# A change to a kernel

A Trainium2 kernel in Tile. Each change is traced through the code before it is run; then its result is given, and at the end why.

## The inputs

From the reference program:

~~~python
D_MODEL = 1024
BATCH = 1
SEQ = 2048
DEPTH = 1
CTX_LEN = 256
GRID_W = 64
HEAD_SIZE = 64
N_HEADS_A = 16
WIDTH_A = N_HEADS_A * HEAD_SIZE
WIDTH_B = D_MODEL
CONV_K = 31
LORA_W = 64
LORA_A = 64
RWKV_COLS = 3 * WIDTH_A + 2 * LORA_W + 2 * LORA_A
IN_COLS = RWKV_COLS + WIDTH_A + 2 * WIDTH_B + WIDTH_B + 2 * D_MODEL
MOD_COLS = 3 * D_MODEL
NORM_EPS = 1e-6
LNX_EPS = 64e-5
LN_EPS = 1e-5
kernel_name = 'bidir_rwkv7_conformer_hybrid_dit'
_first_inputs = setup_inputs
_narrow_inputs = setup_inputs
~~~

The reference program's inputs, by name, type and shape:

~~~text
x: float32 [1, 2048, 1024]
c: float32 [1, 1024]
ctx: float32 [1, 256, 1024]
c_ctx: float32 [1024]
norm_w: float32 [1, 1024]
w_mod: float32 [1, 1024, 3072]
b_mod: float32 [1, 3072]
w_in: float32 [1, 1024, 9472]
mu_shift: float32 [1, 3328]
w0: float32 [1, 2, 1024]
w2: float32 [1, 2, 64, 1024]
a0: float32 [1, 2, 1024]
a2: float32 [1, 2, 64, 1024]
k_k: float32 [1, 1024]
k_a: float32 [1, 1024]
r_k: float32 [1, 16, 64]
lnx_w: float32 [1, 1024]
lnx_b: float32 [1, 1024]
conv_w: float32 [1, 31, 1024]
conv_b: float32 [1, 1024]
cln_w: float32 [1, 1024]
cln_b: float32 [1, 1024]
w_proj_a: float32 [1, 1024, 1024]
w_proj_b: float32 [1, 1024, 1024]
w_out: float32 [1, 1024, 1024]
final_norm_w: float32 [1024]
~~~

## The kernel

This version passes the check below. Parts that the changes do not touch are left out, as marked.

~~~python
import math
from contextlib import ExitStack
import concourse.bass as bass
import concourse.tile as tile
from concourse import mybir
from concourse._compat import with_exitstack
from concourse.masks import make_identity
F32 = mybir.dt.float32
F16 = mybir.dt.float16
I32 = mybir.dt.int32
AF = mybir.ActivationFunctionType
ALU = mybir.AluOpType
PSUM = bass.MemoryType.PSUM
DRAM = bass.MemoryType.DRAM
P = 128
NK = 8
D = 1024
TC = 256
TL = 2048
T = TC + TL
L = 64
NCH = T // L
NPAIR = 8
LAM = -math.exp(-0.5)
GRID_W = 64
CONV_K = 31
HALO = CONV_K // 2
LNX_EPS = 64e-5
LN_EPS = 1e-5
NORM_EPS = 1e-6
SEGS = [(0, 256)] + [(TC + 512 * i, 512) for i in range(4)]
C_MU, C_W0, C_A0, C_KK, C_KA, C_RK, C_LW, C_LB, C_CB, C_CLW, C_CLB, C_NW, C_BM, C_CW = (
    0, 26, 42, 58, 66, 74, 82, 90, 98, 106, 114, 122, 130, 154)
NPP = 154 + 31 * 8
NEARLY = 21
NCV = 2.6
TFL = (2, 1, 2, 3)
GF = 8
NCF = 3
WB2 = 3
NSUB = 24
PST = 2
TPC = 8
FSI = (1, 2, 3, 4)
FEND = 0.845
# ... lines 46 to 49 left out
SDV = (0, 1)
SXB = 4
G0 = (0,0,2,2)
NWB = 6
NGB = 2
@with_exitstack
def kernel_body(ctx, tc, x, xT, cc, pp, w_in, w_mod, w_lora, w_pa, w_pb, w_out, fnw, bmg, out):
    nc = tc.nc
    V, S, G, PE = nc.vector, nc.scalar, nc.gpsimd, nc.tensor
    def pool(stk, name, bufs, side="left", psum=False):
        kw = dict(space=PSUM) if psum else dict(side=side)
        return stk.enter_context(tc.tile_pool(name=name, bufs=bufs, reuse_waits="tile", **kw))
    cp = ctx.enter_context(tc.tile_pool(name="cp", bufs=1))
    dr = ctx.enter_context(tc.tile_pool(name="dr", bufs=1, space=DRAM))
    bkD = [dr.tile([P, 2, NCH, 2, L], F32, name=f"bkD{p}") for p in range(NPAIR)]
    arD = [dr.tile([P, 2, NCH, 2, L], F32, name=f"arD{p}") for p in range(NPAIR)]
    vD = [dr.tile([P, 2, T], F32, name=f"vD{p}") for p in range(NPAIR)]
    boD = [dr.tile([P, TL], F32, name=f"boD{p}") for p in range(NPAIR)]
    gaD = [dr.tile([P, TL], F32, name=f"gaD{p}") for p in range(NPAIR)]
    maD = [dr.tile([P, TL], F32, name=f"maD{p}") for p in range(NPAIR)]
    yaD = [dr.tile([P, TL], F32, name=f"yaD{p}") for p in range(NPAIR)]
    mbD = [dr.tile([P, TL], F32, name=f"mbD{p}") for p in range(NPAIR)]
    zcD = [dr.tile([P, TL], F32, name=f"zcD{p}") for p in range(NPAIR)]
    gbD = [dr.tile([P, TL], F32, name=f"gbD{p}") for p in range(NPAIR)]
    mgD = [dr.tile([P, TL], F32, name=f"mgD{p}") for p in range(NPAIR)]
    TA = [dr.tile([P, 2, NCH, 32], F32, name=f"TA{p}") for p in range(NPAIR)]
    TB = [dr.tile([2, 32, 2, NCH, 32], F32, name=f"TB{p}") for p in range(NPAIR)]
    cuD = [[dr.tile([P, 32, 32], F32, name=f"cu{a}{b}") for b in range(2)] for a in range(2)]
    wpD = [[dr.tile([P, NK, D], F16, name=f"wp{m}{j}") for j in range(2)] for m in range(2)]
    grD = dr.tile([D], F32, name="grD")
    loD = dr.tile([P, 4, T], F16, name="loD")
    ident = cp.tile([P, P], F32, name="ident")
    make_identity(nc, ident)
    ones = cp.tile([P, P], F32, name="ones")
    G.memset(ones, 1.0)
    bones = cp.tile([P, P], F32, name="bones")
# ... lines 86 to 88 left out
    cen = cp.tile([P, P], F32, name="cen")
    V.scalar_tensor_tensor(cen, bones, -1.0 / 64, ident, op0=ALU.mult, op1=ALU.add)
    msk = cp.tile([P, 2, P], F32, name="msk")
# ... lines 92 to 99 left out
    par = cp.tile([P, NPP], F32, name="par")
    nc.sync.dma_start(par, pp)
    hpar = cp.tile([P, 58], F32, name="hpar")
    V.tensor_scalar(hpar, par[:, 0:58], 0.5, None, op0=ALU.mult)
    omu = cp.tile([P, 26], F32, name="omu")
    V.tensor_scalar(omu, par[:, C_MU:C_MU + 26], -1.0, 1.0, op0=ALU.mult, op1=ALU.add)
    hka = cp.tile([P, 8], F32, name="hka")
    V.tensor_scalar(hka, par[:, C_KA:C_KA + 8], 0.5, None, op0=ALU.mult)
    oka = cp.tile([P, 8], F32, name="oka")
    V.tensor_scalar(oka, hka, -1.0, 1.0, op0=ALU.mult, op1=ALU.add)
    hkk = cp.tile([P, 8], F32, name="hkk")
    V.tensor_scalar(hkk, par[:, C_KK:C_KK + 8], 0.5, None, op0=ALU.mult)
    hcl = cp.tile([P, 16], F32, name="hcl")
    V.tensor_scalar(hcl, par[:, C_CLW:C_CLW + 16], 0.5, None, op0=ALU.mult)
    eps = cp.tile([P, 3], F32, name="eps")
# ... lines 115 to 117 left out
    mk32 = cp.tile([P, 1, 32], F32, name="mk32")
# ... lines 119 to 122 left out
    PL = cp.tile([P, NPAIR, 2, NCH], F32, name="PL")
    mod = cp.tile([P, 16, 2], F32, name="mod")
    modA = cp.tile([P, 8, 2], F32, name="modA")
    smask = cp.tile([P, 4], F32, name="smask")
    G.memset(smask, 1.0)
    i4 = cp.tile([P, P], F32, name="i4")
# ... lines 129 to 131 left out
    smask2 = cp.tile([P, 2], F32, name="smask2")
# ... lines 133 to 136 left out
    def pow2(pool, src, n):
        f = pool.tile([P, n], F32, name="p2f", bufs=2)
        V.tensor_scalar(f, src, 1e-30, 1e30, op0=ALU.max, op1=ALU.min)
        t = pool.tile([P, n], I32, name="p2t", bufs=2)
        V.tensor_scalar(t, f.bitcast(I32), 1, None, op0=ALU.logical_shift_right)
        V.tensor_scalar(t, t, 0x1FC00000, None, op0=ALU.add)
        V.tensor_scalar(t, t, 0x7F800000, None, op0=ALU.bitwise_and)
        t2 = pool.tile([P, n], I32, name="p2x", bufs=2)
        V.tensor_scalar(t2, t, 0x7F800000, None, op0=ALU.bitwise_xor)
        sc = pool.tile([P, 2 * n], F32, name="p2s", bufs=8)
        V.tensor_scalar(sc[:, 0:n], t2.bitcast(F32), 2.0 ** 13, None, op0=ALU.mult)
        V.tensor_scalar(sc[:, n:2 * n], t.bitcast(F32), 2.0 ** -14, None, op0=ALU.mult)
        return sc
    def load_w1(src, wp, wbufs):
        wf = wp.tile([P, NK, P], F32, name="wf", bufs=1)
        nc.sync.dma_start(wf, src)
        ss = wp.tile([P, 1], F32, name="wss", bufs=2)
        if wp is wp1:
            jk = wp.tile([P, NK, P], F16, name="wjk", bufs=1)
        else:
            jk = fp.tile([P, NK, P], F16, name="wjk", tag="f5", bufs=4)
        S.activation(jk, wf, AF.Square, accum_out=ss)
        return wf, wbufs, ss
    def load_w2(st, wp, pspool, tag):
        wf, wbufs, ss = st
        gt = "g" if wp is wp1 and wbufs == NGB else ""
        hi = wp.tile([P, NK, P], F16, name="whi", tag="whi" + gt, bufs=wbufs)
        lo = wp.tile([P, NK, P], F16, name="wlo", tag="wlo" + gt, bufs=wbufs)
        pf = pspool.tile([P, 512], F32, name="pf2", tag=tag)
        PE.matmul(pf[:, 0:1], ones, ss, start=True, stop=True)
        sc = pow2(wp, pf[:, 0:1], 1)
        S.activation(hi, wf, AF.Copy, scale=sc[:, 0:1])
        V.scalar_tensor_tensor(lo, wf, sc[:, 0:1], hi, op0=ALU.mult, op1=ALU.subtract)
        return hi, lo, sc[:, 1:2]
    def load_w(src, wp, pspool, tag, wbufs):
        return load_w2(load_w1(src, wp, wbufs), wp, pspool, tag)
    def mm3(ps, whi, wlo, xhi, xlo):
        for k in range(NK):
            PE.matmul(ps, whi[:, k, :], xhi(k), start=(k == 0), stop=False)
            PE.matmul(ps, whi[:, k, :], xlo(k), start=False, stop=False)
            PE.matmul(ps, wlo[:, k, :], xhi(k), start=False, stop=(k == NK - 1))
    sh_ = ctx.enter_context(ExitStack())
    hp = pool(sh_, "hp", 1)
    hH = hp.tile([P, NK, TL], F16, name="hH")
    hL = hp.tile([P, NK, TL], F16, name="hL")
    cs = cp.tile([P, NK, 2], F32, name="cs")
    hsc = cp.tile([P, 2], F32, name="hsc")
    lsc = cp.tile([P, 5], F32, name="lsc")
    wpU = [cp.tile([P, NK], F32, name=f"wpU{m}") for m in range(2)]
    s1 = ctx.enter_context(ExitStack())
    hc = pool(s1, "hc", 1, "right")
    hHc = hc.tile([P, NK, TC], F16, name="hHc")
    hLc = hc.tile([P, NK, TC], F16, name="hLc")
    wp1 = pool(s1, "wp1", 1)
    p1 = pool(s1, "p1", 1)
    psg = pool(s1, "psg", 3, psum=True)
    psk = pool(s1, "psk", 1, psum=True)
    s0 = ctx.enter_context(ExitStack())
    p0 = pool(s0, "p0", 2)
    ps0 = pool(s0, "ps0", 2, psum=True)
    nc.sync.dma_start(cs, cc)
    ct0 = p0.tile([P, NK, 2], F32, name="ct0", bufs=1)
# ... lines 199 to 202 left out
    def load_x(si):
        t0, w = SEGS[si]
        xts[si] = p0.tile([P, NK, 512], F32, name="xt", tag="xt", bufs=2)
        for k in range(0, NK, 4):
            nc.sync.dma_start(xts[si][:, k:k + 4, :w], xT[:, k:k + 4, t0:t0 + w])
    def stats(si):
        t0, w = SEGS[si]
        pq = ps0.tile([P, 512], F32, name="pq")
        acc = None
        for k in range(NK):
            sq = p0.tile([P, 512], F32, name="sq", tag="sx", bufs=SXB)
# ... lines 214 to 222 left out
        rs = p0.tile([P, 512], F32, name="rs")
# ... lines 224 to 226 left out
    def make_h(si):
        t0, w = SEGS[si]
        j = 1 if si == 0 else 0
        xt, rs = xts.pop(si), rss.pop(si)
        dh = hHc if si == 0 else hH[:, :, t0 - TC:t0 - TC + w]
        dl = hLc if si == 0 else hL[:, :, t0 - TC:t0 - TC + w]
        for k in range(NK):
            xs = p0.tile([P, 512], F32, name="xs", tag="sx", bufs=SXB)
            V.scalar_tensor_tensor(xs[:, :w], xt[:, k, :w], mA[:, k, j:j + 1], rs[:, :w], op0=ALU.mult, op1=ALU.mult)
            S.activation(dh[:, k, :], xs[:, :w], AF.Identity, bias=mS[:, k, j:j + 1])
            V.scalar_tensor_tensor(dl[:, k, :], xs[:, :w], mS[:, k, j:j + 1], dh[:, k, :], op0=ALU.add, op1=ALU.subtract)
    load_x(0)
    pmo = ps0.tile([P, 32], F32, name="pmo", bufs=1)
    mrows = []
    def mod_cols():
        nb, mrow = mrows.pop(0)
        for t in range(4):
            PE.matmul(pmo[:, 8 * nb + 2 * t:8 * nb + 2 * t + 2], mrow[:, t * P:(t + 1) * P], ident[0:2, 0:2], start=True, stop=True)
    for nb in range(4):
        pm = ps0.tile([2, 512], F32, name="pm", tag="pq")
# ... lines 247 to 252 left out
        mrow = p0.tile([2, 512], F32, name="mrow", tag="mrow", bufs=2)
# ... lines 254 to 267 left out
    hb = p0.tile([P, NK, 2], F32, name="hb", bufs=1)
    hs_ = p0.tile([P, 3], F32, name="hs_", bufs=1)
# ... lines 270 to 272 left out
    pq = ps0.tile([P, 512], F32, name="pq")
    PE.matmul(pq[:, 0:1], ones, hs_[:, 2:3], start=True, stop=True)
    V.tensor_copy(hsc, pow2(p0, pq[:, 0:1], 1))
    mA = p0.tile([P, NK, 2], F32, name="mA", bufs=1)
    mS = p0.tile([P, NK, 2], F32, name="mS", bufs=1)
# ... lines 278 to 280 left out
    def load_gate(nb):
        wg = p0.tile([P, NK, 512], F32, name="xt", tag="xt", bufs=2)
        for k in range(0, NK, 4):
            nc.sync.dma_start(wg[:, k:k + 4, :], w_mod[nb, :, k:k + 4, :])
        gws.append(wg)
    def gate_row():
        for nb in range(2):
            pm = ps0.tile([2, 512], F32, name="pm", tag="pq")
            for k in range(NK):
                PE.matmul(pm, cs[:, k, :], gws[nb][:, k, :], start=(k == 0), stop=(k == 7))
            gsl = slice(nb * 512, nb * 512 + 512)
            mrow = p0.tile([2, 512], F32, name="mrow", tag="mrow", bufs=2)
            V.tensor_copy(mrow, pm)
            brow = p0.tile([2, 512], F32, name="brow", tag="mrow", bufs=2)
            nc.sync.dma_start(brow[0:1, :], bmg[gsl].unsqueeze(0))
            V.tensor_tensor(mrow[0:1, :], mrow[0:1, :], brow[0:1, :], op=ALU.add)
            nc.sync.dma_start(grD[gsl].unsqueeze(0), mrow[0:1, :])
    def gemm(wt, t0, w, pool, tag):
        ps = pool.tile([P, 512], F32, name="pg", tag=tag)
        if t0 == 0:
            mm3(ps[:, :w], wt[0], wt[1], lambda k: hHc[:, k, :], lambda k: hLc[:, k, :])
        else:
            mm3(ps[:, :w], wt[0], wt[1], lambda k: hH[:, k, t0 - TC:t0 - TC + w], lambda k: hL[:, k, t0 - TC:t0 - TC + w])
        return ps[:, :w]
    def gemm_parts(wt, t0, ps, nsub):
        o = t0 - TC
        mms = [(k, a, b) for k in range(NK) for a, b in ((0, hH), (0, hL), (1, hH))]
        for m, (k, a, b) in enumerate(mms):
            PE.matmul(ps, wt[a][:, k, :], b[:, k, o:o + 512], start=(m == 0), stop=(m == 23))
            if (m + 1) % (24 // nsub) == 0 and m < 23:
                yield
    def unscale(wt, f, pool, bufs=8):
        un = pool.tile([P, 1], F32, name="un", bufs=bufs)
        V.tensor_scalar(un, wt[2], hsc[:, 1:2], f, op0=ALU.mult, op1=ALU.mult)
        return un
    smk = p1.tile([P, 8, L + 1], F16, name="smk")
    G.memset(smk, 1.0)
    G.memset(smk[:, :, L:L + 1], 0.0)
    smb = p1.tile([P, 8, L + 1], F16, name="smb")
    G.memset(smb, 1.0)
    G.memset(smb[:, :, 0:1], 0.0)
    def tt():
        return pt.tile([P, 8, L + 1], F32, name="tt", tag="t", bufs=8)
    def t5():
        return tt().rearrange("p c l -> p (c l)")[:, 0:512]
    def load_cols(cts):
        ws = []
        for ct in cts:
            wt = load_w(w_in[ct], wp1, psk, "k", NWB)
            un = unscale(wt, 1.0, wp1)
            ws.append((wt, un, ct))
        return ws
    def project(ws, raws, si):
        t0, w = SEGS[si]
        raw = p1.tile([P, 3, 512], F32, name="raw", tag="raw", bufs=2)
        for a, (wt, un, ct) in enumerate(ws):
            pg = gemm(wt, t0, w, psg, "pg")
            S.activation(raw[:, a, :w], pg, AF.Copy, scale=un)
        ed = p1.tile([P, 3, 64], F32, name="ed", bufs=1)
        if 1 <= si <= 3:
            G.tensor_copy(ed[:, :len(ws), :], raw[:, :len(ws), w - 64:w])
        raws[si] = (raw, ed)
    def mix(ws, raws, si):
# ... lines 344 to 347 left out
        for a, (wt, un, ct) in enumerate(ws):
            M = p1.tile([P, 512], F32, name="M", tag="M", bufs=6)
            S.activation(M[:, :w], raw[:, a, :w], AF.Copy, scale=omu[:, ct:ct + 1])
            Ms.append(M)
        sh = p1.tile([P, 3, 512], F32, name="sh", tag="sh", bufs=1)
# ... lines 353 to 372 left out
        for a, (wt, un, ct) in enumerate(ws):
            V.scalar_tensor_tensor(Ms[a][:, :w], sh[:, a, :w], par[:, C_MU + ct:C_MU + ct + 1], Ms[a][:, :w], op0=ALU.mult, op1=ALU.add)
        return Ms
    def use_lora(si, Ms):
        t0, w = SEGS[si]
        S.activation(Ms[0][:, :w], Ms[0][:, :w], AF.Tanh)
        lx = p0.tile([P, 2, 2, 512], F16, name="lx", bufs=1)
        ss = p0.tile([P, 1], F32, name="lss", bufs=2)
        S.activation(lx[:, 0, 0, :w], Ms[1][:, :w], AF.Square, accum_out=ss)
        pf = psk.tile([P, 512], F32, name="pfl", tag="k")
        PE.matmul(pf[:, 0:1], ones, ss, start=True, stop=True)
        sc = pow2(p0, pf[:, 0:1], 1)
# ... lines 385 to 391 left out
    def new_units():
        Asb = pt.tile([P, 32, 32], F32, name="Asb", bufs=1)
        A21 = pt.tile([P, 32, 32], F32, name="A21", bufs=1)
        return Asb, A21
    later = []
    def invert(Asb, A21, stores):
        AU = pt.tile([P, 32, 32], F32, name="AU", tag="AU", bufs=1)
        V.transpose(AU.rearrange("p s t -> p t s"), Asb.rearrange("p u t -> p t u"))
        X = pt.tile([P, 32, 32], F32, name="X", bufs=1)
        G.memset(X, 0.0)
        G.memset(X.rearrange("p s t -> p (s t)")[:, ::33], 1.0)
        tmp = pt.tile([P, 256], F32, name="tmp", bufs=1)
# ... lines 404 to 409 left out
        DF = pt.tile([P, 32, 32], F32, name="DF", tag="AU", bufs=1)
        V.transpose(DF.rearrange("p u s -> p s u"), X)
        later.append(lambda: invert2(Asb, A21, DF, stores))
    def invert2(Asb, A21, DF, stores):
        for half in range(2):
            us = slice(16 * half, 16 * half + 16)
            pf = psF.tile([P, 16, 32], F32, name="pf")
# ... lines 417 to 423 left out
            pf = psF.tile([P, 16, 32], F32, name="pf")
# ... lines 425 to 435 left out
    def products(si, p, t0, w, kM, rM, kkh, w2a2, units, ubase):
# ... lines 437 to 440 left out
        lt = pt.tile([P, 4, 512], F16, name="lt", bufs=1)
        nc.sync.dma_start(lt[:, :, :w], loD[:, :, t0:t0 + w])
        wlh, wll, uw, wsc = w2a2
        ua = pt.tile([P, 1], F32, name="ua", bufs=2)
        V.tensor_tensor(ua, wsc, lsc[:, SEGS.index((t0, w)):SEGS.index((t0, w)) + 1], op=ALU.mult)
        def lora(ps, q):
            PE.matmul(ps, wlh[:, q, :], lt[:, q, :w], start=True, stop=False)
            PE.matmul(ps, wll[0:64, q, :], lt[0:64, q, :w], start=False, stop=True)
        Asb, A21 = units
        sgs, Eis, tas, kds, bks, ars = [], [], [], [], [], []
        for d in range(2):
            ca = d * 8 + p
            pw = psw.tile([P, 512], F32, name="pw")
# ... lines 454 to 465 left out
        for d in range(2):
            ca = d * 8 + p
            pa = psw.tile([P, 512], F32, name="pa", tag="pw")
# ... lines 469 to 477 left out
        for d in range(2):
# ... lines 479 to 490 left out
            bk = pt.tile([P, 8, 2, L], F32, name="bk")
            ar = pt.tile([P, 8, 2, L], F32, name="ar")
# ... lines 493 to 505 left out
            pA = psA.tile([P, 8, 64], F32, name="pA")
# ... lines 507 to 521 left out
            if d == 0 and t0 > 0:
                V.scalar_tensor_tensor(kd, rM, par[:, C_RK + p:C_RK + p + 1], kd, op0=ALU.mult, op1=ALU.mult)
                pb = psk.tile([P, 512], F32, name="pb", tag="k")
# ... lines 525 to 530 left out
    def use_pair(p, si, Ms):
        t0, w = SEGS[si]
        if si == 0:
            wlf = t5().rearrange("p (q c) -> p q c", q=4)
            nc.sync.dma_start(wlf, w_lora[p])
            wlh = pt.tile([P, 4, P], F16, name="wlh", bufs=1)
            wll = pt.tile([P, 4, P], F16, name="wll", bufs=1)
            ss = pt.tile([P, 1], F32, name="wlss", bufs=1)
            S.activation(wlh, wlf, AF.Square, accum_out=ss)
            pf = psk.tile([P, 512], F32, name="pfw", tag="k")
            PE.matmul(pf[:, 0:1], ones, ss, start=True, stop=True)
            sc = pow2(pt, pf[:, 0:1], 1)
            S.activation(wlh, wlf, AF.Copy, scale=sc[:, 0:1])
            V.scalar_tensor_tensor(wll, wlf, sc[:, 0:1], wlh, op0=ALU.mult, op1=ALU.subtract)
            uw = pt.tile([P, 2], F32, name="uw", bufs=1)
# ... lines 546 to 554 left out
        pk = psk.tile([P, 512], F32, name="pk", tag="k")
# ... lines 556 to 589 left out
        if si % 2 == 0:
            b = si // 2 - 1
            invert(*cur["u"], [(p, 0, 4 + 16 * b, 16, 0), (p, 1, 4 + 16 * (1 - b), 16, 16)])
    gdst = dict(ga=(26, gaD), ma=(58, maD), gb=(50, gbD), mb=(66, mbD))
    def gate_unit(nm, ct, wt, un, i, psp, tag, tile, nsub=1):
        dst = gdst[nm][1]
        pg = psp.tile([P, 512], F32, name="pg", tag=tag)
        yield from gemm_parts(wt, TC + 512 * i, pg, nsub)
        tg = tile()
        S.activation(tg, pg, AF.Tanh, scale=un)
        if nm[0] == "g":
            gs = tile()
            S.activation(gs, pg, AF.Copy, scale=un)
            V.scalar_tensor_tensor(tg, tg, 1.0, gs, op0=ALU.add, op1=ALU.mult)
        else:
            V.tensor_scalar(tg, tg, 0.5, 0.5, op0=ALU.mult, op1=ALU.add)
        nc.sync.dma_start(dst[ct][:, 512 * i:512 * (i + 1)], tg)
    gates = [(nm, ct) for nm in ("ga", "gb", "mb", "ma") for ct in range(NK)]
    early, gates = gates[:NEARLY], gates[NEARLY:]
    def early_gen():
        nxt = None
        for n, (nm, ct) in enumerate(early):
            wt = nxt or load_w(w_in[gdst[nm][0] + ct], wp1, psk, "k", NGB)
            un = unscale(wt, 0.5, wp1)
            nxt = None
            for i in range(4):
                for _ in gate_unit(nm, ct, wt, un, i, psg, "pg", t0_ if s0_open else t5):
                    pass
                if i == 1 and n + 1 < len(early):
                    nm2, ct2 = early[n + 1]
                    nxt = load_w(w_in[gdst[nm2][0] + ct2], wp1, psk, "k", NGB)
                yield
    s0_open = [1]
    def t0_():
        return p0.tile([P, 512], F32, name="g0", tag="sx", bufs=SXB)
    pfill = early_gen()
    tail = []
    def fillpe(n=1):
        for _ in range(n):
            next(pfill, None)
    jobs = [((24, 25), use_lora)]
    for p in range(NPAIR):
        jobs.append(((8 + p, 16 + p, p), lambda si, Ms, p=p: use_pair(p, si, Ms)))
    ws_next = load_cols(jobs[0][0])
    pend = []
    for j, (cts, use) in enumerate(jobs):
# ... lines 636 to 661 left out
        if j == 0:
# ... lines 663 to 665 left out
            gate_row()
            s0.close()
            s0_open.clear()
            pt = pool(s1, "pt", 2)
            psw = pool(s1, "psw", 2, psum=True)
            psA = pool(s1, "psA", 1, psum=True)
            psF = pool(s1, "psF", 1, psum=True)
    tail.append(1)
    while later:
        fillpe(TFL[0])
        later.pop(0)()
    for f, r_, w_, i_ in pend:
        f(i_, mix(w_, r_, i_))
        while later:
            fillpe(TFL[3])
            later.pop(0)()
    for _ in pfill:
        pass
    s1.close()
    NSTEP = NPAIR * 9
    sf = ctx.enter_context(ExitStack())
    pG = pool(ctx, "pG", 2, psum=True)
    sb = ctx.enter_context(ExitStack())
    b1 = pool(sb, "b1", 1, "right")
    bp = pool(sb, "bp", 2, "right")
    wp2 = pool(sf, "wp2", 1)
    fp = pool(sf, "fp", 2)
    zps = ctx.enter_context(ExitStack())
    zp = pool(zps, "zp", 2, "right")
    pX = pool(sb, "pX", 2, psum=True)
    pS = pool(sb, "pS", 2, psum=True)
    pC = pool(sb, "pC", 2, psum=True)
    NTT = 3
    Tt = [b1.tile([P, 2, 2, 4, 2, 32], F32, name=f"Tt{i}") for i in range(NTT)]
    for t in Tt:
        G.memset(t, 0.0)
    Sc = [[b1.tile([P, 64], F32, name=f"Sc{d}{i}") for i in range(2)] for d in range(2)]
    Sb = [[b1.tile([P, P], F32, name=f"Sb{d}{i}") for i in range(2)] for d in range(2)]
# ... lines 704 to 706 left out
    st = {}
    def prep(g):
        p, s = divmod(g, 9)
        ks = slice(4 * s, 4 * s + 4)
        bk = bp.tile([P, 2, 4, P], F32, name="bk")
        nc.sync.dma_start(bk, bkD[p][:, :, ks].rearrange("p d c i l -> p d c (i l)"))
        ar = bp.tile([P, 2, 4, P], F32, name="ar")
        nc.sync.dma_start(ar, arD[p][:, :, ks].rearrange("p d c i l -> p d c (i l)"))
        vv = bp.tile([P, 2, 256], F32, name="vv")
        nc.sync.dma_start(vv, vD[p][:, :, 256 * s:256 * s + 256])
        nq = 64 if s == 0 else P
# ... lines 718 to 725 left out
        sc = bp.tile([P, 2, 4, 2, P], F32, name="sc")
        BK = bp.tile([P, 2, 4, P], F32, name="BK")
        UV = bp.tile([P, 2, 4, P], F32, name="UV")
        G.memset(UV[0:64], 0.0)
        yield
        for d in range(2):
            pb = pC.tile([P, 4, P], F32, name="pbk", tag="pC")
# ... lines 733 to 736 left out
            pv = pC.tile([P, 4, P], F32, name="pvt", tag="pC")
# ... lines 738 to 741 left out
            ps = [pC.tile([P, 4, P], F32, name="psc", tag="pC") for _ in range(2)]
# ... lines 743 to 750 left out
        st[g] = dict(ar=ar, sc=sc, BK=BK, UV=UV)
    ys = {}
    def readout(p, i):
        y = ys.pop(i)
        sl = slice(512 * i, 512 * (i + 1))
        bo = bp.tile([P, 512], F32, name="bo", bufs=1)
        nc.sync.dma_start(bo, boD[p][:, sl])
        vn = bp.tile([P, 512], F32, name="vn", bufs=1)
        nc.sync.dma_start(vn, vD[p][:, 0, TC + 512 * i:TC + 512 * (i + 1)])
        ga = bp.tile([P, 512], F32, name="ga", bufs=1)
        nc.sync.dma_start(ga, gaD[p][:, sl])
        sq = bp.tile([P, 512], F32, name="sqy", bufs=1)
        S.activation(sq, y, AF.Square)
        pv = pC.tile([P, 512], F32, name="pv", tag="pC")
# ... lines 765 to 774 left out
    def chunk(p, k, e, t):
        c = k % 4
        ar, sc, BK, UV = e["ar"], e["sc"], e["BK"], e["UV"]
        px, xs, psy = [None] * 2, [None] * 2, [None] * 2
        for d in range(2):
            px[d] = pX.tile([P, 192], F32, name="px")
# ... lines 781 to 785 left out
        for d in range(2):
            xs[d] = bp.tile([P, 64], F32, name="xs", bufs=4)
# ... lines 788 to 794 left out
        for d in range(2):
            psy[d] = pS.tile([P, P], F32, name="psy")
        if k < NCH - 1:
            for d in range(2):
                for hs in H2:
                    PE.matmul(psy[d][hs, 0:64], BK[:, d, c, hs], UV[:, d, c, hs], start=True, stop=True)
                pre = bp.tile([P, 64], F32, name="pre", bufs=4)
# ... lines 802 to 806 left out
        if k >= 4:
            for d in range(2):
# ... lines 809 to 817 left out
                if k < 20:
                    if i not in ys:
                        ys[i] = bp.tile([P, 512], F32, name="y", tag="y", bufs=6)
# ... lines 821 to 824 left out
    def f5():
        return fp.tile([P, 512], F32, name="f5", tag="f5", bufs=4)
    def conv_gen(ct, z, cw):
        for i in range(4):
            acc = zp.tile([P, 512], F32, name="acc")
            S.activation(acc, z[:, 512 * i:512 * i + 512], AF.Identity, scale=cw[:, 0:1], bias=par[:, C_CB + ct:C_CB + ct + 1])
            for k in range(1, CONV_K):
                V.scalar_tensor_tensor(acc, z[:, k + 512 * i:k + 512 * i + 512], cw[:, k:k + 1], acc, op0=ALU.mult, op1=ALU.add)
                yield
            nc.sync.dma_start(zcD[ct][:, 512 * i:512 * i + 512], acc)
    def glu_tile(ct, wu, wg):
        unu = unscale(wu, 0.5, wp2)
        cw = zp.tile([P, CONV_K], F32, name="cw")
        V.tensor_scalar(cw, par[:, C_CW + CONV_K * ct:C_CW + CONV_K * (ct + 1)], unu, None, op0=ALU.mult)
        ung = unscale(wg, 0.5, wp2)
        z = zp.tile([P, TL + 2 * HALO], F32, name="z", bufs=2)
        G.memset(z[:, 0:HALO], 0.0)
        G.memset(z[:, HALO + TL:], 0.0)
        for i in range(4):
            pg = pG.tile([P, 512], F32, name="pg", tag="pG")
            yield from gemm_parts(wg, TC + 512 * i, pg, NSUB)
            tg = f5()
            S.activation(tg, pg, AF.Tanh, scale=ung)
            yield
            pu = pG.tile([P, 512], F32, name="pg", tag="pG")
            yield from gemm_parts(wu, TC + 512 * i, pu, NSUB)
            V.scalar_tensor_tensor(z[:, HALO + 512 * i:HALO + 512 * (i + 1)], tg, 1.0, pu, op0=ALU.add, op1=ALU.mult)
            yield
        convs.append(conv_gen(ct, z, cw))
    convs = []
    c_ = {}
    zqs = ctx.enter_context(ExitStack())
    def tile_list():
        gs = [(nm, c2, w_in[gdst[nm][0] + c2]) for nm, c2 in gates]
        for ct in range(NK):
            yield ("wu", ct, w_in[34 + ct])
            yield ("wg", ct, w_in[42 + ct])
            yield from gs[(ct * GF) // NK:((ct + 1) * GF) // NK]
        yield from gs[GF:]
    def fill_gen():
        tl = list(tile_list())
        prs = [(m, ct) for m in range(2) for ct in range(NK)]
        ng = len(gates)
        w1 = [load_w1(tl[0][2], wp2, WB2)]
        w2 = [load_w2(w1.pop(), wp2, pG, "pG")]
        w1.append(load_w1(tl[1][2], wp2, WB2))
        wu = None
        for n, (nm, ct, src) in enumerate(tl):
            wt = w2.pop(0)
            def second():
                if w1:
                    w2.append(load_w2(w1.pop(), wp2, pG, "pG"))
            def first():
                if n + 2 < len(tl):
                    w1.append(load_w1(tl[n + 2][2], wp2, WB2))
            def chore(pr):
                m, c2 = pr
                w1.append(load_w1((w_pb, w_pa)[m][c2], wp2, WB2))
                yield
                pt_ = load_w2(w1.pop(), wp2, pG, "pG")
                for j in range(2):
                    nc.sync.dma_start(wpD[m][j][:, c2, :], pt_[j].rearrange("p k c -> p (k c)"))
                V.tensor_copy(wpU[m][:, c2:c2 + 1], pt_[2])
            def ahead(npr):
                second()
                for _ in range(npr):
                    yield from chore(prs.pop(0))
                first()
                yield
            if nm == "wu":
                wu = wt
                for _ in ahead(0):
                    pass
                yield
                continue
            un = unscale(wt, 0.5, wp2)
            if nm == "wg":
                u = glu_tile(ct, wu, wt)
                ah = ahead(0)
            else:
                u = (y for i in range(4) for y in unit4(nm, ct, wt, un, i))
                ah = ahead(min(len(prs), -(-len(prs) // ng)))
                ng -= 1
            for m, _ in enumerate(u):
                if m + 1 in (NSUB, 2 * NSUB, 3 * NSUB):
                    next(ah, None)
                yield
            for _ in ah:
                pass
    def unit4(nm, ct, wt, un, i):
        yield from gate_unit(nm, ct, wt, un, i, pG, "pG", f5, NSUB)
        yield
    def filler():
        nrm, ncv, cred = None, 0, 0
        for _ in fill_gen():
            cred += NCV * 4 / NSUB
            while cred >= 1:
                cred -= 1
                if convs and next(convs[0], 1) == 1:
                    convs.pop(0)
                    ncv += 1
            if ncv == NK:
                if nrm is None:
                    zps.close()
                    c_["zq"] = pool(zqs, "zq", 1, "right")
                    nrm = conv_norm(0, f5)
# ... lines 931 to 941 left out
    def load_res(wpool, nm, m):
        w = (wpool.tile([P, NK, NK, P], F16, name=f"wH{nm}"), wpool.tile([P, NK, NK, P], F16, name=f"wL{nm}"), wpU[m])
        for q in range(4):
            for j in range(2):
                nc.sync.dma_start(w[j][:, 2 * q:2 * q + 2].rearrange("p c k e -> p c (k e)"), wpD[m][j][:, 2 * q:2 * q + 2, :])
        return w
    def split(xpool, cw_, psp, tag, src, tmp, nb=2):
        ss = cw_.tile([P, NK], F32, name="ss8")
# ... lines 950 to 953 left out
        s1_ = cw_.tile([P, 1], F32, name="s1_")
        V.tensor_reduce(s1_, ss, axis=mybir.AxisListType.X, op=ALU.add)
        pf = psp.tile([P, 512], F32, name="pfs", tag=tag)
        PE.matmul(pf[:, 0:1], ones, s1_, start=True, stop=True)
        sc = pow2(cw_, pf[:, 0:1], 1)
        hi = xpool.tile([P, NK, 512], F16, name="xhi", tag="xhi", bufs=nb)
        lo = xpool.tile([P, NK, 512], F16, name="xlo", tag="xlo", bufs=nb)
# ... lines 961 to 966 left out
    def proj(w, ct, x3, cw_, psp, tag):
        ps = psp.tile([P, 512], F32, name="pp", tag=tag)
        mm3(ps, w[0][:, ct], w[1][:, ct], lambda k: x3[0][:, k, :], lambda k: x3[1][:, k, :])
        un = cw_.tile([P, 1], F32, name="unp", bufs=4)
        V.tensor_tensor(un, w[2][:, ct:ct + 1], x3[2], op=ALU.mult)
        return ps, un
    def conv_norm(i, tmp):
        q1 = c_["zq"]
        sl = slice(512 * i, 512 * (i + 1))
        zc = q1.tile([P, NK, 512], F32, name="zc", bufs=1)
# ... lines 977 to 979 left out
        mu = q1.tile([P, 512], F32, name="muz", tag="muz", bufs=1)
# ... lines 981 to 985 left out
        pm = pG.tile([P, 512], F32, name="pmu", tag="pG")
        PE.matmul(pm, ones, mu, start=True, stop=True)
        S.activation(mu, pm, AF.Copy, scale=1.0 / D)
        qs = q1.tile([P, 512], F32, name="qsz", bufs=1)
# ... lines 990 to 999 left out
        pv = pG.tile([P, 512], F32, name="pva", tag="pG")
        PE.matmul(pv, ones, qs, start=True, stop=True)
        rs = q1.tile([P, 512], F32, name="rsz", tag="muz", bufs=1)
# ... lines 1003 to 1016 left out
    def conv_branch():
        with ExitStack() as stk:
            q0 = pool(stk, "q0", 1)
            q1 = pool(stk, "q1", 2)
            cw_ = pool(stk, "cw1", 2)
            def tmp():
                return cw_.tile([P, 512], F32, name="tc5", tag="tc", bufs=6)
            wb = load_res(q0, "b", 0)
            def norm_split(i):
                if i > 0:
                    yield from conv_norm(i, tmp)
                zc = c_["zc"]
                c_["x3"] = yield from split(q1, cw_, pG, "pG", lambda k: zc[:, k, :], tmp)
            nrm = norm_split(0)
            while next(nrm, 1) is None:
                next(nrm, None)
                yield
            for i in range(4):
                x3 = c_["x3"]
                nrm = norm_split(i + 1) if i < 3 else iter(())
                for ct in range(NK):
                    mb = tmp()
                    nc.sync.dma_start(mb, mbD[ct][:, 512 * i:512 * (i + 1)])
                    ps, un = proj(wb, ct, x3, cw_, pG, "pG")
                    V.scalar_tensor_tensor(mb, ps, un, mb, op0=ALU.mult, op1=ALU.mult)
                    nc.sync.dma_start(mgD[ct][:, 512 * i:512 * (i + 1)], mb)
                    for _ in range(3):
                        next(nrm, None)
                    yield
                for _ in nrm:
                    pass
        zqs.close()
        a0 = pool(ctx, "a0", 1)
        cw_ = pool(ctx, "cw2", 2)
        def tmp():
            return cw_.tile([P, 512], F32, name="tc5", tag="tc", bufs=6)
        wa = load_res(a0, "a", 1)
        c_.update(wa=wa, a0=a0, cw=cw_, tmp=tmp)
        while "ready" not in c_:
            yield
        yield from mix_split(ORDER[0])
        for ct in range(NK):
            mix_proj(ORDER[0], ct)
            yield
        yield from mix_split(ORDER[1])
        c_["first"] = True
    def mix_split(i):
        ya = c_["a0"].tile([P, NK, 512], F32, name="ya")
        for k in range(NK):
            nc.sync.dma_start(ya[:, k, :], yaD[k][:, 512 * i:512 * (i + 1)])
        yield
        c_["ya"] = yield from split(c_["a0"], c_["cw"], pG, "pG", lambda k: ya[:, k, :], c_["tmp"], 1)
    def mix_proj(i, ct):
        sl = slice(512 * i, 512 * (i + 1))
        if ct == 0:
            c_["mg"] = c_["a0"].tile([P, NK, 512], F32, name="mg")
        ma = c_["tmp"]()
        nc.sync.dma_start(ma, maD[ct][:, sl])
        mb = c_["tmp"]()
        nc.sync.dma_start(mb, mgD[ct][:, sl])
        ps, un = proj(c_["wa"], ct, c_["ya"], c_["cw"], pG, "pG")
        V.scalar_tensor_tensor(ma, ps, un, ma, op0=ALU.mult, op1=ALU.mult)
        V.tensor_tensor(c_["mg"][:, ct, :], mb, ma, op=ALU.add)
    ORDER = (1, 2, 0, 3)
    fill = filler()
    NF = (8 * NSUB + 1) * NK + 4 * NSUB * len(gates)
    NEND = int(TPC * 4 * NSTEP * FEND)
    cnt = dict(done=0, n=0)
    prv = [None]
    def tick():
        cnt["n"] += 1
        if prv[0] is not None and cnt["n"] % PST == 0:
            next(prv[0], None)
        want = min(cnt["n"] * NF // NEND, NF)
        while cnt["done"] < want:
            next(fill, None)
            cnt["done"] += 1
# ... lines 1094 to 1096 left out
    for g in range(NSTEP):
# ... lines 1098 to 1101 left out
        prv[0] = prep(g + 1) if g + 1 < NSTEP else None
        e = st.pop(g)
        for c in range(4):
            k = 4 * s + c
            chunk(p, k, e, Tt[g % NTT])
            tick()
            if cnt["n"] >= NEND and cb is None:
                for _ in fill:
                    pass
                sf.close()
                sh_.close()
                cb = conv_branch()
            if cb is not None:
                next(cb, None)
            if k == 27:
# ... lines 1117 to 1120 left out
            if k == 35:
                readout(p, 0)
                readout(p, 3)
        if prv[0] is not None:
            for _ in prv[0]:
                pass
    while "first" not in c_:
        next(cb, None)
    sb.close()
    c1 = pool(ctx, "c1", 1, "right")
    psc = pool(ctx, "psC", 5, psum=True)
    a0, cw_, tmp = c_["a0"], c_["cw"], c_["tmp"]
    fnb = c1.tile([P, D], F32, name="fnb")
    nc.sync.dma_start(fnb, fnw.partition_broadcast(P))
    grow = c1.tile([P, D], F32, name="grow")
    nc.sync.dma_start(grow, grD.partition_broadcast(P))
    wo = []
    def out_weights(nb):
        hs = slice(nb * 512, nb * 512 + 512)
        wof = c1.tile([P, NK, 512], F32, name="wof")
        nc.sync.dma_start(wof, w_out[:, :, hs])
        H = c1.tile([P, NK, 512], F16, name=f"woH{nb}")
        Lo = c1.tile([P, NK, 512], F16, name=f"woL{nb}")
        ss = cw_.tile([P, 1], F32, name="wss")
        yield
        S.activation(H, wof, AF.Square, accum_out=ss)
        yield
        pf = psc.tile([P, 512], F32, name="pfo", tag="pp")
        PE.matmul(pf[:, 0:1], ones, ss, start=True, stop=True)
        sc = c1.tile([P, 2], F32, name=f"wosc{nb}")
# ... lines 1151 to 1156 left out
    def out_rows(i, m3):
        for tt_ in range(4):
            r0 = 512 * i + 128 * tt_
            ts_ = slice(tt_ * 128, tt_ * 128 + 128)
            xr = c1.tile([P, D], F32, name="xr", bufs=2)
            nc.sync.dma_start(xr, x[r0:r0 + 128, :])
            o = c1.tile([P, D], F32, name="o", bufs=2)
            for nh in range(2):
                hs = slice(nh * 512, nh * 512 + 512)
                H, Lo, sc = wo[nh]
                uo = cw_.tile([P, 1], F32, name="uo")
                V.tensor_tensor(uo, m3[2], sc[:, 1:2], op=ALU.mult)
                po = psc.tile([P, 512], F32, name="po", tag="pp")
# ... lines 1170 to 1175 left out
            s2 = cw_.tile([P, 2], F32, name="s2")
# ... lines 1177 to 1181 left out
    def run(gen):
        try:
            while True:
                next(gen)
        except StopIteration as ex:
            return ex.value
    def both():
        yield from out_weights(0)
        yield from out_weights(1)
# ... lines 1191 to 1203 left out
_INS = ["x", "xT", "cc", "pp", "w_in", "w_mod", "w_lora", "w_pa", "w_pb", "w_out", "fnw", "bmg"]
def _layout(i):
    import numpy as np
    def cols(a, n):
        return np.asarray(a).reshape(n, 128).T
    def tiles(w, n):
        return np.asarray(w).reshape(8, 128, n, 128).transpose(2, 1, 0, 3)
# ... lines 1211 to 1225 left out
        "w_in": tiles(i["w_in"], 74),
        "w_mod": np.asarray(i["w_mod"]).reshape(8, 128, 6, 512).transpose(2, 1, 0, 3),
        "w_lora": lora,
        "w_pa": tiles(i["w_proj_a"], 8),
        "w_pb": tiles(i["w_proj_b"], 8),
# ... lines 1231 to 1234 left out
def kernel(**inputs):
# ... lines 1236 to 1241 left out
    for name in _INS:
        a = np.ascontiguousarray(lay[name])
        arrays[f"in_{name}_dram"] = a
        args.append(nc.dram_tensor(f"in_{name}_dram", a.shape, mybir.dt.from_np(a.dtype), kind="ExternalInput").ap())
    args.append(nc.dram_tensor("out_0_dram", (TL, D), F32, kind="ExternalOutput").ap())
# ... lines 1247 to 1251 left out
~~~

## The check

Each version is built for the chip and then run in the instruction-level simulator with its race detector on. The run must end, and the outputs must be finite and agree with the reference within bounds. A version can fail by a data race, a semaphore race, a deadlock, NaN or inf, wrong values, a read of memory that it has not written, or a refusal by the build. The simulator fills memory that was never written with NaN and refuses most reads of bytes that still belong to an earlier tile. Tile gives a tile its slot at its first write; tiles of one tag take their slots in the order in which the code first writes them, while other ready work may be reordered; a deadlock over slots is found when the kernel is built. The race detector takes semaphore waits and drains, with what follows from them, as order. Queue order serves between TensorE's matmuls and transposes, except in the row-tile case below; on another engine it does not order a compute instruction's write after an earlier compute instruction's read, whatever the distance. It also counts as data races, when nothing orders them, two engines on one PSUM bank and 32-partition quadrant, reads included; two matmuls from different row tiles of one tiling mode into one bank and quadrant; and two Pool instructions in which different Q7 cores both read or both write the same 16 partitions, the cores being counted from each operand's start partition. A wait on an engine's compute instruction covers its earlier compute instructions. Most reads of SBUF or PSUM bytes last written under another tensor's name are refused, padding included.

## Change 1, to the kernel above

~~~diff
--- before.py
+++ after.py
@@ -32,24 +32,25 @@
 C_MU, C_W0, C_A0, C_KK, C_KA, C_RK, C_LW, C_LB, C_CB, C_CLW, C_CLB, C_NW, C_BM, C_CW = (
     0, 26, 42, 58, 66, 74, 82, 90, 98, 106, 114, 122, 130, 154)
 NPP = 154 + 31 * 8
-NEARLY = 21
+NEARLY = 22
 NCV = 2.6
 TFL = (2, 1, 2, 3)
-GF = 8
+GF = 4
 NCF = 3
 WB2 = 3
 NSUB = 24
 PST = 2
 TPC = 8
 FSI = (1, 2, 3, 4)
-FEND = 0.845
+FEND = 0.84
 PF0 = 2
 PF1 = 9
 ST0 = 0
 ST1 = 1
 SDV = (0, 1)
 SXB = 4
-G0 = (0,0,2,2)
+G0 = (0, 1, 1, 2)
+GA = 1
 NWB = 6
 NGB = 2
 @with_exitstack
@@ -134,42 +135,41 @@
         V.tensor_reduce(smask2[:, m:m + 1], i4.rearrange("p (g m) -> p g m", m=2)[:, :, m], axis=mybir.AxisListType.X, op=ALU.add)
     V.tensor_scalar(smask, smask, -1.0, 1.0, op0=ALU.mult, op1=ALU.add)
     V.tensor_scalar(smask2, smask2, -1.0, 1.0, op0=ALU.mult, op1=ALU.add)
-    def pow2(pool, src, n):
-        f = pool.tile([P, n], F32, name="p2f", bufs=2)
+    def pow2(pool, src, n, bufs=8):
+        f = pool.tile([P, n], F32, name="p2f", bufs=1)
         V.tensor_scalar(f, src, 1e-30, 1e30, op0=ALU.max, op1=ALU.min)
-        t = pool.tile([P, n], I32, name="p2t", bufs=2)
+        t = pool.tile([P, n], I32, name="p2t", bufs=1)
         V.tensor_scalar(t, f.bitcast(I32), 1, None, op0=ALU.logical_shift_right)
         V.tensor_scalar(t, t, 0x1FC00000, None, op0=ALU.add)
         V.tensor_scalar(t, t, 0x7F800000, None, op0=ALU.bitwise_and)
-        t2 = pool.tile([P, n], I32, name="p2x", bufs=2)
+        t2 = pool.tile([P, n], I32, name="p2x", bufs=1)
         V.tensor_scalar(t2, t, 0x7F800000, None, op0=ALU.bitwise_xor)
-        sc = pool.tile([P, 2 * n], F32, name="p2s", bufs=8)
+        sc = pool.tile([P, 2 * n], F32, name="p2s", bufs=bufs)
         V.tensor_scalar(sc[:, 0:n], t2.bitcast(F32), 2.0 ** 13, None, op0=ALU.mult)
         V.tensor_scalar(sc[:, n:2 * n], t.bitcast(F32), 2.0 ** -14, None, op0=ALU.mult)
         return sc
-    def load_w1(src, wp, wbufs):
-        wf = wp.tile([P, NK, P], F32, name="wf", bufs=1)
+    def load_w1(src):
+        wf = wgp.tile([P, NK, P], F32, name="wf")
         nc.sync.dma_start(wf, src)
-        ss = wp.tile([P, 1], F32, name="wss", bufs=2)
-        if wp is wp1:
-            jk = wp.tile([P, NK, P], F16, name="wjk", bufs=1)
+        ss = wgp.tile([P, 1], F32, name="wss", bufs=2)
+        if "f5" in jkp:
+            jk = fp.tile([P, NK, P], F16, name="wjk", tag="f5", bufs=4)
         else:
-            jk = fp.tile([P, NK, P], F16, name="wjk", tag="f5", bufs=4)
+            jk = wp1.tile([P, NK, P], F16, name="wjk", bufs=1)
         S.activation(jk, wf, AF.Square, accum_out=ss)
-        return wf, wbufs, ss
-    def load_w2(st, wp, pspool, tag):
-        wf, wbufs, ss = st
-        gt = "g" if wp is wp1 and wbufs == NGB else ""
-        hi = wp.tile([P, NK, P], F16, name="whi", tag="whi" + gt, bufs=wbufs)
-        lo = wp.tile([P, NK, P], F16, name="wlo", tag="wlo" + gt, bufs=wbufs)
+        return wf, ss
+    def load_w2(st, wp, pspool, tag, wbufs):
+        wf, ss = st
+        hi = wp.tile([P, NK, P], F16, name="whi", bufs=wbufs)
+        lo = wp.tile([P, NK, P], F16, name="wlo", bufs=wbufs)
         pf = pspool.tile([P, 512], F32, name="pf2", tag=tag)
         PE.matmul(pf[:, 0:1], ones, ss, start=True, stop=True)
-        sc = pow2(wp, pf[:, 0:1], 1)
+        sc = pow2(wp, pf[:, 0:1], 1, 8 if wp is wp1 else 4)
         S.activation(hi, wf, AF.Copy, scale=sc[:, 0:1])
         V.scalar_tensor_tensor(lo, wf, sc[:, 0:1], hi, op0=ALU.mult, op1=ALU.subtract)
         return hi, lo, sc[:, 1:2]
     def load_w(src, wp, pspool, tag, wbufs):
-        return load_w2(load_w1(src, wp, wbufs), wp, pspool, tag)
+        return load_w2(load_w1(src), wp, pspool, tag, wbufs)
     def mm3(ps, whi, wlo, xhi, xlo):
         for k in range(NK):
             PE.matmul(ps, whi[:, k, :], xhi(k), start=(k == 0), stop=False)
@@ -183,6 +183,9 @@
     hsc = cp.tile([P, 2], F32, name="hsc")
     lsc = cp.tile([P, 5], F32, name="lsc")
     wpU = [cp.tile([P, NK], F32, name=f"wpU{m}") for m in range(2)]
+    jkp = []
+    sg = ctx.enter_context(ExitStack())
+    wgp = pool(sg, "wgp", 1)
     s1 = ctx.enter_context(ExitStack())
     hc = pool(s1, "hc", 1, "right")
     hHc = hc.tile([P, NK, TC], F16, name="hHc")
@@ -539,7 +542,7 @@
             S.activation(wlh, wlf, AF.Square, accum_out=ss)
             pf = psk.tile([P, 512], F32, name="pfw", tag="k")
             PE.matmul(pf[:, 0:1], ones, ss, start=True, stop=True)
-            sc = pow2(pt, pf[:, 0:1], 1)
+            sc = pow2(pt, pf[:, 0:1], 1, 2)
             S.activation(wlh, wlf, AF.Copy, scale=sc[:, 0:1])
             V.scalar_tensor_tensor(wll, wlf, sc[:, 0:1], wlh, op0=ALU.mult, op1=ALU.subtract)
             uw = pt.tile([P, 2], F32, name="uw", bufs=1)
@@ -606,18 +609,32 @@
         nc.sync.dma_start(dst[ct][:, 512 * i:512 * (i + 1)], tg)
     gates = [(nm, ct) for nm in ("ga", "gb", "mb", "ma") for ct in range(NK)]
     early, gates = gates[:NEARLY], gates[NEARLY:]
+    def tile_list():
+        gs = [(nm, c2, w_in[gdst[nm][0] + c2]) for nm, c2 in gates]
+        yield from gs[:GA]
+        gs = gs[GA:]
+        for ct in range(NK):
+            yield ("wu", ct, w_in[34 + ct])
+            yield ("wg", ct, w_in[42 + ct])
+            yield from gs[(ct * GF) // NK:((ct + 1) * GF) // NK]
+        yield from gs[GF:]
+    tl = list(tile_list())
+    w2, w1 = [], []
     def early_gen():
         nxt = None
+        srcs = [w_in[gdst[nm][0] + ct] for nm, ct in early] + [tl[0][2]]
         for n, (nm, ct) in enumerate(early):
-            wt = nxt or load_w(w_in[gdst[nm][0] + ct], wp1, psk, "k", NGB)
-            un = unscale(wt, 0.5, wp1)
-            nxt = None
+            wt = nxt or load_w(srcs[n], wgp, psk, "k", 2)
+            un = unscale(wt, 0.5, wgp, 4)
             for i in range(4):
                 for _ in gate_unit(nm, ct, wt, un, i, psg, "pg", t0_ if s0_open else t5):
                     pass
-                if i == 1 and n + 1 < len(early):
-                    nm2, ct2 = early[n + 1]
-                    nxt = load_w(w_in[gdst[nm2][0] + ct2], wp1, psk, "k", NGB)
+                if i == 1:
+                    nxt = load_w(srcs[n + 1], wgp, psk, "k", 2)
+                    if n + 1 == len(early):
+                        w2.append(nxt)
+                if i == 2 and n + 1 == len(early):
+                    w1.append(load_w1(tl[1][2]))
                 yield
     s0_open = [1]
     def t0_():
@@ -682,6 +699,7 @@
     for _ in pfill:
         pass
     s1.close()
+    jkp.append("f5")
     NSTEP = NPAIR * 9
     sf = ctx.enter_context(ExitStack())
     pG = pool(ctx, "pG", 2, psum=True)
@@ -833,10 +851,10 @@
                 yield
             nc.sync.dma_start(zcD[ct][:, 512 * i:512 * i + 512], acc)
     def glu_tile(ct, wu, wg):
-        unu = unscale(wu, 0.5, wp2)
+        unu = unscale(wu, 0.5, wgp, 4)
         cw = zp.tile([P, CONV_K], F32, name="cw")
         V.tensor_scalar(cw, par[:, C_CW + CONV_K * ct:C_CW + CONV_K * (ct + 1)], unu, None, op0=ALU.mult)
-        ung = unscale(wg, 0.5, wp2)
+        ung = unscale(wg, 0.5, wgp, 4)
         z = zp.tile([P, TL + 2 * HALO], F32, name="z", bufs=2)
         G.memset(z[:, 0:HALO], 0.0)
         G.memset(z[:, HALO + TL:], 0.0)
@@ -854,34 +872,28 @@
     convs = []
     c_ = {}
     zqs = ctx.enter_context(ExitStack())
-    def tile_list():
-        gs = [(nm, c2, w_in[gdst[nm][0] + c2]) for nm, c2 in gates]
-        for ct in range(NK):
-            yield ("wu", ct, w_in[34 + ct])
-            yield ("wg", ct, w_in[42 + ct])
-            yield from gs[(ct * GF) // NK:((ct + 1) * GF) // NK]
-        yield from gs[GF:]
     def fill_gen():
-        tl = list(tile_list())
+        nq = [0]
+        def split_w():
+            nq[0] += 1
+            wp, n = (wp2, 1) if nq[0] % 3 == 2 else (wgp, 2)
+            return load_w2(w1.pop(), wp, pG, "pG", n)
         prs = [(m, ct) for m in range(2) for ct in range(NK)]
         ng = len(gates)
-        w1 = [load_w1(tl[0][2], wp2, WB2)]
-        w2 = [load_w2(w1.pop(), wp2, pG, "pG")]
-        w1.append(load_w1(tl[1][2], wp2, WB2))
         wu = None
         for n, (nm, ct, src) in enumerate(tl):
             wt = w2.pop(0)
             def second():
                 if w1:
-                    w2.append(load_w2(w1.pop(), wp2, pG, "pG"))
+                    w2.append(split_w())
             def first():
                 if n + 2 < len(tl):
-                    w1.append(load_w1(tl[n + 2][2], wp2, WB2))
+                    w1.append(load_w1(tl[n + 2][2]))
             def chore(pr):
                 m, c2 = pr
-                w1.append(load_w1((w_pb, w_pa)[m][c2], wp2, WB2))
+                w1.append(load_w1((w_pb, w_pa)[m][c2]))
                 yield
-                pt_ = load_w2(w1.pop(), wp2, pG, "pG")
+                pt_ = split_w()
                 for j in range(2):
                     nc.sync.dma_start(wpD[m][j][:, c2, :], pt_[j].rearrange("p k c -> p (k c)"))
                 V.tensor_copy(wpU[m][:, c2:c2 + 1], pt_[2])
@@ -897,7 +909,7 @@
                     pass
                 yield
                 continue
-            un = unscale(wt, 0.5, wp2)
+            un = unscale(wt, 0.5, wgp, 4)
             if nm == "wg":
                 u = glu_tile(ct, wu, wt)
                 ah = ahead(0)
@@ -1109,6 +1121,7 @@
                 for _ in fill:
                     pass
                 sf.close()
+                sg.close()
                 sh_.close()
                 cb = conv_branch()
             if cb is not None:
~~~

### Trace

**1. Hunks in order.**
- Constants: NEARLY 21→22, GF 8→4, FEND .845→.84, G0 altered, new GA=1.
- `pow2`: p2f/p2t/p2x bufs 2→1; p2s bufs becomes a parameter.
- `load_w1`: wf and wss move to the new pool wgp; jk goes to wp1, or to tag f5 of fp once `jkp` is filled.
- `load_w2`: whi/wlo have one tag per pool, count `wbufs`; p2s is 8 in wp1 and 4 elsewhere.
- New stack sg with wgp, between hp and s1.
- `use_pair`: p2s bufs=2 in pt.
- `tile_list`, `tl`, `w1`, `w2` move before `early_gen`. Early tiles use wgp with 2 slots; the last early tile also prepares tl[0] and loads tl[1].
- `jkp.append("f5")` after `s1.close()`.
- `unscale` calls take wgp, bufs 4.
- `fill_gen`: `split_w` picks wp2 (1 slot) when `nq[0] % 3 == 2`, else wgp (2 slots). Before, there was one tag with WB2=3.
- `sg.close()` between `sf.close()` and `sh_.close()`.

**2. pow2 with single scratch buffers.** Can bufs=1 lock? f is read by the first shift, t is rewritten in place, and t2 is read by the sc write. All of these are consumed inside the call, so the next call waits only on finished work. Only `sc` outlives the call. In use_pair two sc tiles allow one pair and the next to be live; the lines that keep `wsc` are left out. Nothing printed fails.

**3. Pool nesting.** Left side: hp, wgp, then wp1/p1/p0 or pt; later hp, wgp, wp2, fp. The closes run fp/wp2, wgp, hp, which is last in, first out. wgp holds wf 4096 B, whi 2×2048, wlo 2×2048 and small tiles. Phase 1 formerly held wf and two "g" slots of each in wp1, so growth is a few small columns. The full total cannot be formed from the printed lines.

**4. wf held across the phase change.** `if i == 2 and n + 1 == len(early): w1.append(load_w1(tl[1][2]))` leaves the only wf slot occupied until `fill_gen`. Would a later `load_cols` need wf? This load is made in unit 87 of 22·4 = 88. `load_cols` for the last job comes within the loop, whose fillpe calls are left out. The printed tail still has fillpe calls and `for _ in pfill`. Nothing printed puts unit 87 before the last `load_cols`; open, not counted.

**5. Names.** `w1` and `w2` are only mutated in `fill_gen`, so closures work. tl[0] is in w2 when fill starts, and w1 holds tl[1] with wss in wgp. Its jk in wp1 is dead scratch. wf is written under its own name before the split reads it.

**6. The list tl.** gates = 32−22 = 10: mb6, mb7, ma0..ma7. GA=1 puts mb6 first. The remaining nine are placed by `(ct*4)//8`, one after ct=1, 3, 5, 7, then five. So tl = 0 mb6, 1 wu0, 2 wg0, 3 wu1, 4 wg1, 5 mb7, 6 wu2, 7 wg2, 8 wu3, 9 wg3, 10 ma0, and so on.

Chores per gate are `-(-len(prs) // ng)`: gate one is ceil(16/10)=2, gate two is ceil(14/9)=2.

**7. Pools chosen by split_w.** Question: does the split by count keep three tiles live as the one 3-slot tag did? G = wgp (2 slots), W = wp2 (1 slot). tl[0] is in G.
- n=0 (mb6): second → #1 G = wu0; chores #2 W, #3 G. At #3, G holds tl[0] and wu0. The write waits for tl[0], whose i=3 matmuls need only pG slots; the chore's pf is freed by pow2, so those matmuls can run ahead. No cycle.
- n=1 (wu0): second → #4 G = wg0. G holds wu0 and chore #3, which frees after its DMAs. Fine.
- n=2 (wg0): second → #5 W = wu1. Chore #2 is finished.
- n=3 (wu1): second → #6 G = wg1.
- n=4 (wg1): second → #7 G = mb7. Live: wu1 in W, wg1 and mb7 in G. Fits.
- n=5 (mb7): second → #8, 8%3=2, W = wu2, after wu1 is done. Chores #9 G, #10 G; the latter waits for chore #9's DMAs or for mb7.
- n=6 (wu2, in W): `for _ in ahead(0)` calls second() → #11, and 11%3=2, so W = wg2.

At #11 wp2's whi and wlo have one slot each, held by wu2. None of wu2's matmuls has been written yet: the wu branch only sets `wu = wt` and continues.

**8. Can wg2 ever get the slot?** wg2's `hi` write needs wu2 released, hence all of wu2's matmuls. Those are in glu_tile as `gemm_parts(wu, ...)`, for i=0..3. Before the first of them the code has `pg = pG.tile(... tag="pG")` filled by `gemm_parts(wg, ...)`.

Could the scheduler move the pu matmuls ahead? pg and pu share tag pG, and tiles of one tag are first written in code order, so pu(0) follows the first write of pg(0). pg(0)'s first matmul reads wg2's whi. Even apart from that, pG has two slots; pu(0) frees only after `V.scalar_tensor_tensor(z..., tg, 1.0, pu...)`, and tg is the Tanh of pg(0). Four pu tiles cannot complete without wg2.

The cycle is: wg2 hi write → release of wu2's hi → pu matmuls → pg(0) → wg2 hi. No other slot is available to wg2, since its pool is fixed by `split_w`.

**9. Was it present before?** One tag with three slots served wu2, the chores and wg2. At the matching point wu held one slot and the chores freed the other two, so wg took a free one. In the new code those free slots are in wgp, and wg2 may not use them. The difference in outcome is explained by free slots, not by the modulus: strict rotation by three would have clashed in the old code as well.

**10. Remaining places.** Credits: after conv 0 is appended there are 2215 yields × 0.4333 ≈ 960 steps, against 8·121 = 968. The last conv is therefore unfinished by the loop, and what follows is in filler's left-out lines; not guessed. FEND gives NEND 1935, with the rest drained by `for _ in fill`. G0's use is left out.

**11. Weighing.** The cycle at tl[6]/tl[7] follows from fixed counts, with no dependence on timing, and is found at build time while slots are allotted. No race or wrong value can be met earlier, because the program is not completed. The forecast is a deadlock over the wp2 whi slot.

Verdict before the run: it deadlocks (chance of passing: 5 in 100).

### Result

The version deadlocked.

~~~text
DeadlockException: Deadlock detected!
Tile wf_23451 (needed by I-23452, InstDMACopy from kernel.py::153) is waiting for a slot of tag 'wf' (without tag= or offset=, a tile's tag is its name) of pool 'wgp' (bufs=1); all of that tag's slots are held by wf_23247.
Tile whi_23434 (needed by I-23449, InstActivation from kernel.py::168) is waiting for a slot of tag 'whi' (without tag= or offset=, a tile's tag is its name) of pool 'wp2' (bufs=1); all of that tag's slots are held by whi_22843.
Tile z_27222 (needed by I-27223, InstMemset from kernel.py::859) is waiting for a slot of tag 'z' (without tag= or offset=, a tile's tag is its name) of pool 'zp' (bufs=2); all of that tag's slots are held by z_23470, z_24973.
Tile wof_43214 (needed by I-43215, InstDMACopy from kernel.py::1154) is waiting for a slot of tag 'wof' (without tag= or offset=, a tile's tag is its name) of pool 'c1' (bufs=1); all of that tag's slots are held by wof_42994.
Tile xr_43574 (needed by I-43575, InstDMACopy from kernel.py::1175) is waiting for a slot of tag 'xr' (without tag= or offset=, a tile's tag is its name) of pool 'c1' (bufs=2); all of that tag's slots are held by xr_43442, xr_43508.
If the tiles on a line above must be live at the same time, raise bufs= for their tag or give some of them another tag.
  line 1260, in kernel: with tile.TileContext(nc) as tc:
~~~

## Trying a fix

Steps 7 and 8 of the trace already found this fault: whi_23434 is wg2's hi tile, whi_22843 is likely wu2's, and `split_w` sent both to the single slot of wp2. The waits on wf_23451 and z_27222 follow. The choice must go by live tiles.

~~~diff
--- before.py
+++ after.py
@@ -874,9 +874,12 @@
     zqs = ctx.enter_context(ExitStack())
     def fill_gen():
-        nq = [0]
-        def split_w():
-            nq[0] += 1
-            wp, n = (wp2, 1) if nq[0] % 3 == 2 else (wgp, 2)
-            return load_w2(w1.pop(), wp, pG, "pG", n)
+        last = [0]
+        def split_w(live):
+            taken = any(t is last[0] for t in live)
+            wp, nb = (wgp, 2) if taken else (wp2, 1)
+            r = load_w2(w1.pop(), wp, pG, "pG", nb)
+            if not taken:
+                last[0] = r
+            return r
         prs = [(m, ct) for m in range(2) for ct in range(NK)]
         ng = len(gates)
@@ -884,7 +887,9 @@
         for n, (nm, ct, src) in enumerate(tl):
             wt = w2.pop(0)
+            def live():
+                return [wt] + w2 + ([wu] if nm == "wg" else [])
             def second():
                 if w1:
-                    w2.append(split_w())
+                    w2.append(split_w(live()))
             def first():
                 if n + 2 < len(tl):
@@ -894,5 +899,5 @@
                 w1.append(load_w1((w_pb, w_pa)[m][c2]))
                 yield
-                pt_ = split_w()
+                pt_ = split_w(live())
                 for j in range(2):
                     nc.sync.dma_start(wpD[m][j][:, c2, :], pt_[j].rearrange("p k c -> p (k c)"))
~~~

At every split at most two other tiles are live. If one holds wp2, at most one is in wgp, so a wgp slot comes free; otherwise wp2 does. wg2 now goes to wgp beside wu2 in wp2, and no pool grows. The remaining risk is a fault hidden behind the deadlock: by step 10's count the last convolution ends after the filler's loop, in left-out lines. That risk is modest. Chance of passing: 82 in 100.

The patched version passed the check.

The run confirms that choosing the slot by live tiles removes the deadlock; the patched version was not run on a chip. This cures the fault: pools and slot counts stay as the change set them, and only the rotation by call count is given up. A chore's tile is not counted as live once its stores are written, so a later split may have to wait for them. The conv risk in the forecast rested on left-out lines and did not show.

## Why change 1 failed

The deciding rule comes from the code and the message: a tile gets a slot only in its own pool and tag, and that slot frees only after its last access, read or write. Before the change one tag with `WB2 = 3` let wg take any free slot, so no call count could tie it to the slot of a tile that was still to be read.

On a chip. The build stops while the instructions are being ordered, so no program exists and nothing reaches a chip.

The trace in hindsight. The verdict before the run was right, and by the real cause. Steps 7 and 8 decided it, and they hold. Recounted: ten late gates, two chores at mb6 and at mb7, calls 8 and 11 both 2 modulo 3, 2504 − 289 = 2215 yields, 8·121 = 968 steps, NEND 1935.

Step 4 stayed open on left-out `fillpe` calls and step 10 on left-out `filler` lines. The patched version keeps the wf load of tl[1] and the same yield and step counts, and it passed, so neither is a fault there. The holder of wf in the message is likely wg2's load, not the early load of step 4.

To carry over. When one pool of n interchangeable slots is split into separate pools chosen by a fixed rule such as a call count, list the calls in order with the extra chores included, and check that no call lands in a pool whose slots are all held by tiles whose last readers stand behind that call's own result.
